# A change to a kernel

A Trainium2 kernel in Tile for eight cores. Each change is traced through the code before it is run; then its result is given, and at the end why.

## The reference

~~~python
import jax, jax.numpy as jnp
from jax import lax
import numpy as np
D_MODEL = 1024
BATCH = 1
SEQ = 2048
DEPTH = 1
HEAD_DIM = 64
CONV_HEADS = 6
CONV_DIM = CONV_HEADS * HEAD_DIM
FOURIER_HEADS = 4
FOURIER_DIM = FOURIER_HEADS * HEAD_DIM
POOL_WINDOWS = (2, 4, 8, 16)
POOL_GROUPS = len(POOL_WINDOWS)
POOL_GROUP_DIM = 96
POOL_DIM = POOL_GROUPS * POOL_GROUP_DIM
MIX_DIM = CONV_DIM + FOURIER_DIM + POOL_DIM
IN_PROJ_DIM = 3 * CONV_DIM + FOURIER_DIM + POOL_DIM
CONV_WIDTH = 3
D_FF = ((8 * D_MODEL // 3 + 255) // 256) * 256
EPS = 1e-6
kernel_name = "hybrid_conv_fourier_pool_encoder"
def rmsnorm(x, g):
    xf = x.astype(jnp.float32)
    y = xf * lax.rsqrt(jnp.mean(xf * xf, axis=-1, keepdims=True) + EPS)
    return (y * g.astype(jnp.float32)).astype(x.dtype)
def short_gated_conv(b_gate, c_gate, h, w_conv):
    u = c_gate * h
    up = jnp.pad(u, ((0, 0), (1, 1), (0, 0)))
    s = u.shape[1]
    conv = (w_conv[0] * up[:, 0:s] + w_conv[1] * up[:, 1:s + 1] + w_conv[2] * up[:, 2:s + 2])
    return b_gate * conv
def fourier_mix(u, w_f):
    b, s, _ = u.shape
    uh = u.astype(jnp.float32).reshape(b, s, FOURIER_HEADS, HEAD_DIM)
    f = jnp.real(jnp.fft.fft2(uh, axes=(1, 3), norm="ortho")).astype(u.dtype)
    y = jnp.einsum("bshd,hde->bshe", f, w_f)
    return y.reshape(b, s, FOURIER_DIM)
def multiscale_pool(u, w_p, scale):
    b, s, _ = u.shape
    ug = u.reshape(b, s, POOL_GROUPS, POOL_GROUP_DIM)
    uf = ug.astype(jnp.float32)
    cs = jnp.concatenate([jnp.zeros((b, 1, POOL_GROUPS, POOL_GROUP_DIM), jnp.float32),
                          jnp.cumsum(uf, axis=1)], axis=1)
    t = jnp.arange(s)
    outs = []
    for g, w in enumerate(POOL_WINDOWS):
        lo = jnp.clip(t - w // 2, 0, s)
        hi = jnp.clip(t + w // 2, 0, s)
        cnt = (hi - lo).astype(jnp.float32)[None, :, None]
        mean = (cs[:, hi, g] - cs[:, lo, g]) / cnt
        outs.append(mean - uf[:, :, g])
    pooled = jnp.stack(outs, axis=2).astype(u.dtype)
    y = jnp.einsum("bsgd,gde->bsge", pooled, w_p).reshape(b, s, POOL_DIM)
    return y * scale
def swiglu(x, w1, w3, w2):
    return (jax.nn.silu(x @ w1) * (x @ w3)) @ w2
def setup_float32(seed: int = 0) -> dict:
    key = jax.random.key(0)
    ks = jax.random.split(key, 16)
    f32 = jnp.float32
    nrm = lambda k, shape, fan: jax.random.normal(k, shape, f32) * (fan ** -0.5)
    return {
        "x": jax.random.normal(ks[0], (BATCH, SEQ, D_MODEL), f32),
        "g_mix": 1.0 + 0.02 * jax.random.normal(ks[1], (DEPTH, D_MODEL), f32),
        "w_in": nrm(ks[2], (DEPTH, D_MODEL, IN_PROJ_DIM), D_MODEL),
        "w_conv": nrm(ks[3], (DEPTH, CONV_WIDTH, CONV_DIM), CONV_WIDTH),
        "w_fourier": nrm(ks[4], (DEPTH, FOURIER_HEADS, HEAD_DIM, HEAD_DIM), HEAD_DIM),
        "w_pool": nrm(ks[5], (DEPTH, POOL_GROUPS, POOL_GROUP_DIM, POOL_GROUP_DIM), POOL_GROUP_DIM),
        "pool_scale": 1.0 + 0.02 * jax.random.normal(ks[6], (DEPTH, POOL_DIM), f32),
        "w_out": nrm(ks[7], (DEPTH, MIX_DIM, D_MODEL), MIX_DIM),
        "g_ffn": 1.0 + 0.02 * jax.random.normal(ks[8], (DEPTH, D_MODEL), f32),
        "w1": nrm(ks[9], (DEPTH, D_MODEL, D_FF), D_MODEL),
        "w3": nrm(ks[10], (DEPTH, D_MODEL, D_FF), D_MODEL),
        "w2": nrm(ks[11], (DEPTH, D_FF, D_MODEL), D_FF),
        "g_final": 1.0 + 0.02 * jax.random.normal(ks[12], (D_MODEL,), f32),
    }
def reference_float32(x, g_mix, w_in, w_conv, w_fourier, w_pool, pool_scale, w_out,
              g_ffn, w1, w3, w2, g_final):
    c0 = CONV_DIM
    for l in range(DEPTH):
        xn = rmsnorm(x, g_mix[l])
        z = xn @ w_in[l]
        b_gate = z[..., 0:c0]
        c_gate = z[..., c0:2 * c0]
        h = z[..., 2 * c0:3 * c0]
        u_f = z[..., 3 * c0:3 * c0 + FOURIER_DIM]
        u_p = z[..., 3 * c0 + FOURIER_DIM:]
        y_a = short_gated_conv(b_gate, c_gate, h, w_conv[l])
        y_b = fourier_mix(u_f, w_fourier[l])
        y_c = multiscale_pool(u_p, w_pool[l], pool_scale[l])
        y = jnp.concatenate([y_a, y_b, y_c], axis=-1)
        x = x + y @ w_out[l]
        x = x + swiglu(rmsnorm(x, g_ffn[l]), w1[l], w3[l], w2[l])
    return rmsnorm(x, g_final)
_drawn_inputs = setup_float32
def setup_float32(seed=0):
    import zlib
    import numpy as np
    out = dict(_drawn_inputs(seed))
    spreads = {}
    factors = {'g_mix': 2.682, 'pool_scale': 19.852, 'g_ffn': 20.891, 'g_final': 24.031}
    for name, (base, spread) in spreads.items():
        noise = np.random.default_rng([zlib.crc32(name.encode()), seed]).standard_normal(out[name].shape)
        drawn = base * np.exp(spread * noise) if base else spread * noise
        out[name] = __import__('jax').numpy.asarray(drawn.astype(out[name].dtype))
    for name, factor in factors.items():
        out[name] = (out[name] * factor).astype(out[name].dtype)
    return out
def setup_inputs():
    return {k: jnp.asarray(v).astype(jnp.bfloat16) for k, v in setup_float32(0).items()}
def reference(**inputs):
    out = reference_float32(**{k: v.astype(jnp.float32) for k, v in inputs.items()})
    return jax.tree.map(lambda v: v.astype(jnp.bfloat16), out)
~~~

## The kernel

This version passes the check below. Lines that stand in the diff are not repeated here, as marked.

~~~python
import numpy as np
import ml_dtypes
import concourse.bass as bass
import concourse.tile as tile
from concourse import mybir
from concourse.replica_groups import get_cc_xor_peer_info
BF = mybir.dt.bfloat16
F32 = mybir.dt.float32
AF = mybir.ActivationFunctionType
ALU = mybir.AluOpType
S, D, FF = 2048, 1024, 2816
NCORE = 8
# ... lines 13 to 32 stand in the diff
    cs = np.zeros((128, 256), np.float32)
    for h in range(2):
# ... lines 35 to 73 stand in the diff
    out = outs[0][0]
    pid = nc.partition_id()
    groups = [list(range(NCORE))]
    mm = nc.tensor.matmul
    V, A, G = nc.vector, nc.scalar, nc.gpsimd
    def after(inst, dep, sync=True):
        cls = mybir.DependencyClass.Sync if sync else mybir.DependencyClass.NoSync
        tc.add_manual_dep(
            inst.ins, dep.ins.name, mybir.DependencyInfo(cls, mybir.DependencyReason.DATA), reason="order"
        )
    with (
        tc.sbuf_pool(name="keep", bufs=1) as keep,
        tc.sbuf_pool(name="wff", bufs=1) as wff,
        tc.psum_pool(name="ps", bufs=8) as pp,
        tc.manual_schedule(engines={mybir.EngineType.PE, mybir.EngineType.SP}),
# ... lines 89 to 263 stand in the diff
            csb = s1.tile([128, 258], F32, name="csb", bufs=3)
# ... lines 265 to 278 stand in the diff
            t0 = s1.tile([128, 256], F32, name="t0", bufs=3)
            V.tensor_tensor(u[:], csbs[c][:], b[:, 0:258], ALU.mult)
            A.activation(t0[:], u[:, 0:256], AF.Copy, scale=prm[:, 16 + c : 17 + c])
# ... lines 282 to 402 stand in the diff
        fins, off = [], 0
        for i, (r0, n) in enumerate(chunks):
            w = D * n // 128
            fins.append(wff.tile([128, 7, w], BF, name=f"fin{i}", offset=off))
            off += 7 * w * 2
        gcm = tc.collective(replica_groups=groups, shared_outs=[f[:] for f in fins], sems=len(chunks))
        cc = gcm.__enter__()
        cc.wait_entry_barrier(synchronizes=[f[:] for f in fins])
        outv = out.rearrange("(r q) n -> r q n", r=8)
        def gather(i, src):
            r0, n = chunks[i]
            h = 128 // n
            w = D // h
            dst, sem = fins[i], cc.sems[i]
            last = i == len(chunks) - 1
            engs = [mybir.EngineType.Pool, mybir.EngineType.SP] + ([mybir.EngineType.Activation] if last else [])
            for arm in tc.SwitchCoreId(engs):
                rank = arm.logical % 8
                base = arm.logical - rank
                peer = [get_cc_xor_peer_info(base + r, r, node_id_4=arm.node_id_4) for r in range(8)]
                if rank:
                    cc.remote_dma(
                        dst[:, rank - 1, :],
                        src,
                        remote_sem=sem,
                        pid=peer[rank].peer_pid,
                        routing_id=peer[rank].peer_routing_id,
                        dma_engine_mask=peer[rank].peer_dma_mask,
                    )
                else:
                    nc.sync.dma_start(out[r0 : r0 + n, :].rearrange("q (j c) -> j q c", j=h), src)
                    total = sum(bin(p.peer_dma_mask).count("1") for p in peer[1:])
                    cc.wait_inc(sem, total, acquire=[dst[:]])
                    for j in range(h):
                        eng = A if last and j % 2 else nc.sync
                        eng.dma_start(
                            outv[1:8, r0 : r0 + n, w * j : w * j + w].rearrange("r q n -> q r n"),
                            dst[n * j : n * j + n],
                        )
        def finish(i, b):
            h = 128 // chunks[i][1]
            w = D // h
            c0 = 16 + 2 * i
            pc = bank()
            mm(pc[:, 0:1], comb[:, (h - 2) * 64 : (h - 2) * 64 + 128], st[:, c0 : c0 + 1], start=True, stop=True)
            A.activation(st[:, c0 + 1 : c0 + 2], pc[:, 0:1], AF.Sqrt, bias=epst[:])
            ob = s2.tile([128, w], BF, name=f"ob{i}")
            V.reciprocal(st[:, 26 + i : 27 + i], st[:, c0 + 1 : c0 + 2])
            V.scalar_tensor_tensor(ob[:], b[:, 0:w], st[:, 26 + i : 27 + i], gfin[h][:], ALU.mult, ALU.mult)
            gather(i, ob[:])
        prev = None
# ... lines 454 to 460 stand in the diff
                    mm(
                        b[n * j : n * j + n, 0:w],
# ... lines 463 to 474 stand in the diff
        gcm.__exit__(None, None, None)
        s2cm.__exit__(None, None, None)
~~~

## The check

Each version is built for the chip and then run in the instruction-level simulator with its race detector on. The run must end, and the outputs must be finite and agree with the reference within bounds. A version can fail by a data race, a semaphore race, a deadlock, NaN or inf, wrong values, a read of memory that it has not written, or a refusal by the build. The simulator fills memory that was never written with NaN and refuses most reads of bytes that still belong to an earlier tile. Tile gives a tile its slot at its first write; tiles of one tag take their slots in the order in which the code first writes them, while other ready work may be reordered; a deadlock over slots is found when the kernel is built.

## Change 1, to the kernel above

~~~diff
--- before.py
+++ after.py
@@ -13,20 +13,22 @@
 ROWS = S // NCORE
 EPS = 1e-6
 WINS = (2, 4, 8, 16)
-HALO = 8
-BAND = 136
 def input_shard_spec():
     return {}
 def _tables():
     bf = ml_dtypes.bfloat16
+    dft = np.zeros((NCORE, 128, 3072), np.float32)
     s = np.arange(1024)
-    dft = np.zeros((NCORE, 128, 8, 512), np.float32)
     for r in range(NCORE):
-        for par in range(2):
-            k = 256 * r + 2 * np.arange(128) + par
-            ph = 2 * np.pi * ((s[:, None] * k[None, :]) % S) / S
+        for cls in (0, 2):
+            k = 256 * r + 4 * np.arange(64) + cls
+            ph = 2 * np.pi * ((s[:512, None] * k[None, :]) % S) / S
             m = np.concatenate([np.cos(ph), np.sin(ph)], 1)
-            dft[r, :, :, 256 * par : 256 * par + 256] = m.reshape(8, 128, 256).transpose(1, 0, 2)
+            dft[r, :, 256 * cls : 256 * cls + 512] = m.reshape(4, 128, 128).transpose(1, 0, 2).reshape(128, 512)
+        k = 256 * r + 2 * np.arange(128) + 1
+        ph = 2 * np.pi * ((s[:, None] * k[None, :]) % S) / S
+        m = np.concatenate([np.cos(ph), np.sin(ph)], 1)
+        dft[r, :, 1024:] = m.reshape(8, 128, 256).transpose(1, 0, 2).reshape(128, 2048)
     c = np.arange(64)
     th = 2 * np.pi * ((c[:, None] * c[None, :]) % 64) / 64
     nrm = 1.0 / np.sqrt(S * 64.0)
@@ -35,39 +37,35 @@
         cs[64 * h : 64 * h + 64, 64 * h : 64 * h + 64] = np.cos(th) * nrm
         cs[64 * h : 64 * h + 64, 128 + 64 * h : 128 + 64 * h + 64] = -np.sin(th) * nrm
     small = np.concatenate([np.eye(128, dtype=np.float32), cs], 1)
-    band = np.zeros((NCORE, 128, 4, 2, BAND), np.float32)
-    bandh = np.zeros((NCORE, 16, 1032), np.float32)
-    bandh[:, :, 1024] = 1.0
-    bandh[0, :8, 1024] = 0.0
-    bandh[7, 8:, 1024] = 0.0
+    ptab = np.zeros((NCORE, 128, 56), np.float32)
+    ch = np.arange(384).reshape(3, 128).T
+    win = np.array(WINS)[ch // 96]
     for r in range(NCORE):
-        for g, w in enumerate(WINS):
-            full = np.zeros((272, 256), np.float32)
-            for t in range(256):
-                T = 256 * r + t
-                lo, hi = max(T - w // 2, 0), min(T + w // 2, S)
-                for q in range(lo, hi):
-                    full[q - 256 * r + 8, t] = 1.0 / (hi - lo)
-                full[t + 8, t] -= 1.0
-            band[r, :, g, 0] = full[8:136, 0:BAND]
-            band[r, :, g, 1] = full[136:264, 256 - BAND :]
-            bandh[r, 0:8, 256 * g : 256 * g + 256] = full[0:8]
-            bandh[r, 8:16, 256 * g : 256 * g + 256] = full[264:272]
+        for side in range(2):
+            for e in range(8):
+                T = 256 * r + 248 * side + e
+                cnt = np.minimum(T + win // 2, S) - np.maximum(T - win // 2, 0)
+                ptab[r, :, side * 8 + e : 48 : 16] = win / cnt
+        for j in range(3):
+            for i in range(2):
+                w = WINS[j + i]
+                ptab[r, :, 48 + 2 * j + i] = np.where(win[:, j] == w, 1.0 / w, 0.0)
+        ptab[r, :, 54] = 1.0
+    ptab[0, :8, 54] = 0.0
+    ptab[7, 8:16, 54] = 0.0
     return (
-        dft.reshape(NCORE * 128, 4096).astype(bf),
+        dft.reshape(NCORE * 128, 3072).astype(bf),
         small.astype(bf),
         np.concatenate([np.tile(np.eye(n, dtype=np.float32), (128 // n, 128 // n)) for n in (64, 32)], 1),
-        band.reshape(NCORE * 128, 8 * BAND).astype(bf),
-        bandh.reshape(NCORE * 16, 1032).astype(bf),
+        ptab.reshape(NCORE * 128, 56),
     )
 def kernel(tc: tile.TileContext, ins: dict, outs: list) -> None:
     nc = tc.nc
-    dft_np, small_np, comb_np, band_np, bandh_np = _tables()
+    dft_np, small_np, comb_np, ptab_np = _tables()
     dft_d = nc.inline_tensor(dft_np, name="dft_tab")
     small_d = nc.inline_tensor(small_np, name="small_tab")
     comb_d = nc.inline_tensor(comb_np, name="comb_tab")
-    band_d = nc.inline_tensor(band_np, name="band_tab")
-    bandh_d = nc.inline_tensor(bandh_np, name="bandh_tab")
+    ptab_d = nc.inline_tensor(ptab_np, name="pool_tab")
     x = ins["x"][0]
     w_in, w_out = ins["w_in"][0], ins["w_out"][0]
     w1, w3, w2 = ins["w1"][0], ins["w3"][0], ins["w2"][0]
@@ -89,175 +87,207 @@
     ):
         def bank(name="bank"):
             return pp.tile([128, 512], F32, name=name, tag="bank")
-        x1b = keep.tile([128, 2, D], BF, name="x1b")
-        xnT2 = keep.tile([128, 8, ROWS], BF, name="xnT2")
+        x1T = keep.tile([128, 8, ROWS], BF, name="x1T")
+        xg = keep.tile([128, 8, ROWS], BF, name="xg")
+        rb2 = keep.tile([128, ROWS], F32, name="rb2")
         ident = keep.tile([128, 128], BF, name="ident")
         comb = keep.tile([128, 256], F32, name="comb")
-        epst = keep.tile([128, 1], F32, name="epst")
         prm = keep.tile([128, 32], F32, name="prm")
         gfin = {h: keep.tile([128, D // h], BF, name=f"gfin{h}") for h in (2, 4)}
         st = keep.tile([128, 40], F32, name="st")
         neghalf = keep.tile([128, 1], F32, name="neghalf")
-        diag = keep.tile([128, 2, 128], BF, name="diag")
-        def rstd(dst, ss, n=128):
-            V.tensor_scalar(ss, ss, EPS, None, ALU.add)
-            G.tensor_tensor(dst, ss, neghalf[:n, :], ALU.pow)
+        epst = keep.tile([128, 1], F32, name="epst")
+        onesb = keep.tile([128, 128], BF, name="onesb")
         s1cm = tc.sbuf_pool(name="stage1", bufs=1)
         s1 = s1cm.__enter__()
         warm = s1.tile([128, 512], BF, name="warm", tag="wb1")
         V.memset(warm[:], 0.0)
         V.memset(neghalf[:], -0.5)
         V.memset(epst[:], EPS)
+        A.activation(st[:, 38:39], neghalf[:], AF.Square)
         ones = s1.tile([128, 128], F32, name="ones")
         V.memset(ones[:], 1.0)
+        V.memset(onesb[:], 1.0)
         xs = s1.tile([128, 2, D], BF, name="xs")
         xh = s1.tile([16, D], BF, name="xh")
         prow = s1.tile([8, 128], BF, name="prow")
-        prow2 = s1.tile([17, 128], BF, name="prow2")
-        pscr = s1.tile([4, 96], BF, name="pscr")
-        bandh = s1.tile([16, 1032], BF, name="bandh")
-        A.dma_start(ident[:], small_d[:, 0:128])
-        A.dma_start(prow[:], ins["g_mix"].rearrange("o (k p) -> (o k) p", p=128))
+        prow2 = s1.tile([20, 128], BF, name="prow2")
+        ptab = s1.tile([128, 56], F32, name="ptab")
+        wf = s1.tile([128, 8, 256], BF, name="wf", tag="wf")
+        wp = s1.tile([128, 8, 384], BF, name="wp")
+        wbt = [s1.tile([128, 8, 384], BF, name=f"wb{i}", tag=f"wb{i}") for i in range(3)]
+        wpbd = s1.tile([128, 3, 384], BF, name="wpbd")
+        wfb = s1.tile([128, 2, 128], BF, name="wfb")
+        cs = s1.tile([128, 256], BF, name="cs")
+        w_in_v = w_in.rearrange("(k p) n -> p k n", p=128)
+        A.dma_start(wf[:, 0:4, :], w_in_v[:, 0:4, 1152:1408])
+        G.dma_start(ident[:], small_d[:, 0:128])
+        G.dma_start(prow[:], ins["g_mix"].rearrange("o (k p) -> (o k) p", p=128))
         for t in range(2):
             nc.sync.dma_start(xs[:, t, :], x[bass.ds(pid * ROWS + 128 * t, 128), :])
         A.dma_start(xh[0:8, :], x[bass.ds(((pid + 7) % 8) * ROWS + 248, 8), :])
         A.dma_start(xh[8:16, :], x[bass.ds(((pid + 1) % 8) * ROWS, 8), :])
-        A.dma_start(bandh[:], bandh_d[bass.ds(pid * 16, 16), :])
-        wf = s1.tile([128, 8, 256], BF, name="wf", tag="wf")
-        wp = s1.tile([128, 8, 384], BF, name="wp")
-        wbt = [s1.tile([128, 8, 384], BF, name=f"wb{i}", tag=f"wb{i}") for i in range(3)]
-        w_in_v = w_in.rearrange("(k p) n -> p k n", p=128)
-        nc.sync.dma_start(wf[:], w_in_v[:, :, 1152:1408])
-        nc.sync.dma_start(wp[:], w_in_v[:, :, 1408:1792])
-        band = s1.tile([128, 4, 2, BAND], BF, name="band")
-        nc.sync.dma_start(
-            band[:], band_d[bass.ds(pid * 128, 128), :].rearrange("p (g a b) -> p g a b", g=4, a=2)
-        )
+        nc.sync.dma_start(wf[:, 4:8, :], w_in_v[:, 4:8, 1152:1408])
+        for q in range(2):
+            nc.sync.dma_start(wp[:, 4 * q : 4 * q + 4, :], w_in_v[:, 4 * q : 4 * q + 4, 1408:1792])
+        A.dma_start(ptab[:], ptab_d[bass.ds(pid * 128, 128), :])
         nc.sync.dma_start(wbt[1][:], w_in_v[:, :, 384:768])
-        wpl = s1.tile([96, 4, 96], BF, name="wpl")
-        nc.sync.dma_start(wpl[:], ins["w_pool"][0].rearrange("g d e -> d g e"))
+        G.memset(wpbd[:], 0.0)
+        G.memset(wfb[:], 0.0)
+        wpv = ins["w_pool"][0]
+        for g in range(4):
+            a = 96 * g
+            while a < 96 * g + 96:
+                e = min(96 * g + 96, (a // 128 + 1) * 128)
+                i = a // 128
+                G.dma_start(
+                    wpbd[a - 128 * i : e - 128 * i, i, 96 * g : 96 * g + 96], wpv[g, a - 96 * g : e - 96 * g, :]
+                )
+                a = e
         nc.sync.dma_start(prow2[0:8, :], ins["g_ffn"].rearrange("o (k p) -> (o k) p", p=128))
         nc.sync.dma_start(prow2[8:17, :], ins["w_conv"][0].rearrange("w (k p) -> (w k) p", p=128))
-        nc.sync.dma_start(pscr[:], ins["pool_scale"].rearrange("o (k p) -> (o k) p", p=96))
+        nc.sync.dma_start(prow2[17:20, :], ins["pool_scale"].rearrange("o (k p) -> (o k) p", p=128))
         nc.sync.dma_start(wbt[2][:], w_in_v[:, :, 768:1152])
-        wfb = s1.tile([128, 2, 128], BF, name="wfb")
-        G.memset(wfb[:], 0.0)
-        wfv = ins["w_fourier"][0].rearrange("(c h) d e -> h d c e", h=2)
-        for h in range(2):
-            nc.sync.dma_start(wfb[64 * h : 64 * h + 64, :, 64 * h : 64 * h + 64], wfv[h])
-        nc.sync.dma_start(wbt[0][:], w_in_v[:, :, 0:384])
-        cs = s1.tile([128, 256], BF, name="cs")
-        nc.sync.dma_start(cs[:], small_d[:, 128:384])
-        nc.sync.dma_start(comb[:], comb_d[:, :])
         wb_ = bank()
         for i in range(8):
             mm(wb_[:], warm[:, 0:128], warm[:], start=True, stop=True)
         pt = bank()
         mm(pt[:, 0:8], prow[:], ident[0:8, 0:8], start=True, stop=True)
         V.tensor_copy(prm[:, 0:8], pt[:, 0:8])
+        xT = s1.tile([128, 8, ROWS], BF, name="xT")
         xnT = s1.tile([128, 8, 272], BF, name="xnT")
-        xhT = s1.tile([128, 8, 16], BF, name="xhT")
-        junk = s1.tile([128, D], BF, name="junk")
+        junk = s1.tile([128, D], BF, name="junk", tag="M")
         dg = s1.tile([128, 2, 128], F32, name="dg")
         dgh = s1.tile([16, 16], F32, name="dgh")
+        def rstd(dst, ss, n=128):
+            V.tensor_scalar(ss, ss, EPS, None, ALU.add)
+            G.tensor_tensor(dst, ss, neghalf[:n, :], ALU.pow)
+        tb = []
+        for t in range(2):
+            for q in range(2):
+                b = bank()
+                tb.append(b)
+                for i in range(4):
+                    k = 4 * q + i
+                    mm(b[:, 128 * i : 128 * i + 128], xs[:, t, 128 * k : 128 * k + 128], ident[:], start=True, stop=True)
+                if (t, q) == (0, 1):
+                    for i in range(4):
+                        A.activation(
+                            xnT[:, 4 + i, 8:136], b[:, 128 * i : 128 * i + 128], AF.Copy, scale=prm[:, 4 + i : 5 + i]
+                        )
+                else:
+                    V.tensor_tensor(
+                        xnT[:, 4 * q : 4 * q + 4, 8 + 128 * t : 136 + 128 * t],
+                        b[:].rearrange("p (k n) -> p k n", n=128),
+                        prm[:, 4 * q : 4 * q + 4].unsqueeze(2).to_broadcast([128, 4, 128]),
+                        ALU.mult,
+                    )
         for t in range(2):
             A.activation(junk[:], xs[:, t, :], AF.Square, scale=1.0 / 32, accum_out=st[:, t : t + 1])
             rstd(st[:, 4 + t : 5 + t], st[:, t : t + 1])
+        A.activation(junk[0:16, :], xh[:], AF.Square, scale=1.0 / 32, accum_out=st[0:16, 2:3])
+        rstd(st[0:16, 6:7], st[0:16, 2:3], 16)
+        V.tensor_scalar(st[0:16, 7:8], st[0:16, 6:7], ptab[0:16, 54:55], None, ALU.mult)
+        V.tensor_scalar(dgh[:], ident[0:16, 0:16], st[0:16, 7:8], None, ALU.mult)
+        for t in range(2):
             V.tensor_scalar(dg[:, t, :], ident[:], st[:, 4 + t : 5 + t], None, ALU.mult)
             for q in range(2):
-                b = bank()
-                for i in range(4):
-                    k = 4 * q + i
-                    mm(b[:, 128 * i : 128 * i + 128], xs[:, t, 128 * k : 128 * k + 128], ident[:], start=True, stop=True)
-                V.tensor_tensor(
-                    xnT[:, 4 * q : 4 * q + 4, 8 + 128 * t : 136 + 128 * t],
-                    b[:].rearrange("p (k n) -> p k n", n=128),
-                    prm[:, 4 * q : 4 * q + 4].unsqueeze(2).to_broadcast([128, 4, 128]),
-                    ALU.mult,
+                V.tensor_copy(
+                    xT[:, 4 * q : 4 * q + 4, 128 * t : 128 * t + 128], tb[2 * t + q][:].rearrange("p (k n) -> p k n", n=128)
                 )
-        A.activation(junk[0:16, :], xh[:], AF.Square, scale=1.0 / 32, accum_out=st[0:16, 2:3])
-        rstd(st[0:16, 6:7], st[0:16, 2:3], 16)
-        V.tensor_scalar(st[0:16, 7:8], st[0:16, 6:7], bandh[:, 1024:1025], None, ALU.mult)
-        V.tensor_scalar(dgh[:], ident[0:16, 0:16], st[0:16, 7:8], None, ALU.mult)
-        b = bank()
+        U = s1.tile([128, 2, 256], BF, name="U")
+        every = s1.tile([128, 8, 512], BF, name="every", tag="every")
+        hb, ub0, ub1 = bank(), bank(), bank()
+        ub = (ub0, ub1)
+        for t in range(2):
+            for k in range(8):
+                mm(ub[t][:, 0:256], xnT[:, k, 8 + 128 * t : 136 + 128 * t], wf[:, k, :], start=k == 0, stop=k == 7)
+            U_i = V.tensor_scalar(U[:, t, :], ub[t][:, 0:256], st[:, 4 + t : 5 + t], None, ALU.mult)
         for k in range(8):
-            mm(b[:, 16 * k : 16 * k + 16], xh[:, 128 * k : 128 * k + 128], ident[0:16, 0:16], start=True, stop=True)
-        V.tensor_tensor(
-            xhT[:],
-            b[:, 0:128].rearrange("p (k n) -> p k n", n=16),
-            prm[:, 0:8].unsqueeze(2).to_broadcast([128, 8, 16]),
-            ALU.mult,
-        )
-        G.tensor_copy(xnT[:, :, 0:8], xhT[:, :, 0:8])
-        G.tensor_copy(xnT[:, :, 264:272], xhT[:, :, 8:16])
-        U = s1.tile([128, 2, 256], BF, name="U")
-        every = s1.tile([128, 8, 512], BF, name="every")
-        for t in range(2):
-            b = bank()
-            for k in range(8):
-                mm(b[:, 0:256], xnT[:, k, 8 + 128 * t : 136 + 128 * t], wf[:, k, :], start=k == 0, stop=k == 7)
-            V.tensor_scalar(U[:, t, :], b[:, 0:256], st[:, 4 + t : 5 + t], None, ALU.mult)
+            mm(hb[:, 16 * k : 16 * k + 16], xh[:, 128 * k : 128 * k + 128], ident[0:16, 0:16], start=True, stop=True)
+        for side in range(2):
+            V.tensor_tensor(
+                xnT[:, :, 264 * side : 264 * side + 8],
+                hb[:, 0:128].rearrange("p (k n) -> p k n", n=16)[:, :, 8 * side : 8 * side + 8],
+                prm[:, 0:8].unsqueeze(2).to_broadcast([128, 8, 8]),
+                ALU.mult,
+            )
         with tc.collective(replica_groups=groups, shared_outs=[every[:]], sems=1) as cc:
             cc.remote_dma_broadcast_einops(
                 every[:], U[:].rearrange("p a b -> p (a b)"), remote_sem=cc.sems[0], repeat="R p f -> S p R f"
             )
             cc.wait_inc(cc.sems[0], 16, acquire=[every[:]])
+        def proj(w, c, lo, n):
+            b = bank()
+            for k in range(8):
+                mm(b[:, 0:n], w[:, k, 128 * c : 128 * c + 128], xnT[:, k, lo : lo + n], start=k == 0, stop=k == 7)
+            return b
+        pb = [proj(wp, c, 0, 272) for c in range(3)]
         rb = s1.tile([128, 2, 272], F32, name="rb")
         b = bank()
-        mm(b[:, 256:272], ones[0:16, :], dgh[:], start=True, stop=True)
         for t in range(2):
             mm(b[:, 128 * t : 128 * t + 128], ones[:], dg[:, t, :], start=True, stop=True)
+        mm(b[:, 256:272], ones[0:16, :], dgh[:], start=True, stop=True)
         A.copy(rb[:, 0, 8:264], b[:, 0:256])
         A.copy(rb[:, 0, 0:8], b[:, 256:264])
         A.copy(rb[:, 0, 264:272], b[:, 264:272])
         A.activation(rb[:, 1, :], rb[:, 0, :], AF.Square)
-        upr = s1.tile([128, 2, 384], BF, name="upr")
-        uph = s1.tile([16, 384], BF, name="uph")
-        for t in range(2):
-            b = bank()
-            for k in range(8):
-                mm(b[:, 0:384], xnT[:, k, 8 + 128 * t : 136 + 128 * t], wp[:, k, :], start=k == 0, stop=k == 7)
-            hold = A.activation(upr[:, t, :], b[:, 0:384], AF.Copy, scale=st[:, 4 + t : 5 + t])
-        b = bank()
-        for k in range(8):
-            mm(b[0:16, 0:384], xhT[:, k, :], wp[:, k, :], start=k == 0, stop=k == 7)
-        A.activation(uph[:], b[0:16, 0:384], AF.Copy, scale=st[0:16, 7:8])
-        dft = s1.tile([128, 8, 512], BF, name="dft")
-        d = nc.sync.dma_start(dft[:], dft_d[bass.ds(pid * 128, 128), :].rearrange("p (k n) -> p k n", n=512))
-        after(d, hold)
-        wo = s1.tile([128, 5, D], BF, name="wo")
-        wop = s1.tile([96, 4, D], BF, name="wop")
-        nc.sync.dma_start(wo[:], w_out[0:640, :].rearrange("(k p) n -> p k n", p=128))
-        nc.sync.dma_start(wop[:], w_out[640:1024, :].rearrange("(k p) n -> p k n", p=96))
+        upT = s1.tile([128, 3, 272], F32, name="upT")
+        for c in range(3):
+            V.tensor_tensor(upT[:, c, :], pb[c][:, 0:272], rb[:, 0, :], ALU.mult)
+        S2 = s1.tile([128, 3, 272], F32, name="S2")
+        S4 = s1.tile([128, 3, 272], F32, name="S4")
+        S8 = s1.tile([128, 2, 272], F32, name="S8")
+        S16 = s1.tile([128, 272], F32, name="S16")
+        M = s1.tile([128, 3, ROWS], F32, name="M", tag="M")
+        poolT = s1.tile([128, 3, ROWS], BF, name="poolT")
+        V.tensor_tensor(S2[:, :, 1:272], upT[:, :, 0:271], upT[:, :, 1:272], ALU.add)
+        V.tensor_tensor(S4[:, :, 2:271], S2[:, :, 1:270], S2[:, :, 3:272], ALU.add)
+        V.tensor_tensor(S8[:, :, 4:269], S4[:, 1:3, 2:267], S4[:, 1:3, 6:271], ALU.add)
+        G.tensor_tensor(S16[:, 8:264], S8[:, 1, 4:260], S8[:, 1, 12:268], ALU.add)
+        mid = slice(8, 264)
+        for j, (lo, hi) in enumerate(
+            ((S2[:, 0, mid], S4[:, 0, mid]), (S4[:, 1, mid], S8[:, 0, mid]), (S8[:, 1, mid], S16[:, mid]))
+        ):
+            A.activation(M[:, j, :], lo, AF.Copy, scale=ptab[:, 48 + 2 * j : 49 + 2 * j])
+            V.scalar_tensor_tensor(M[:, j, :], hi, ptab[:, 49 + 2 * j : 50 + 2 * j], M[:, j, :], ALU.mult, ALU.add)
+        for side in range(2):
+            V.tensor_tensor(
+                M[:, :, 248 * side : 248 * side + 8],
+                M[:, :, 248 * side : 248 * side + 8],
+                ptab[:, 0:48].rearrange("p (j s e) -> p j s e", s=2, e=8)[:, :, side, :],
+                ALU.mult,
+            )
+        V.tensor_tensor(poolT[:], M[:], upT[:, :, mid], ALU.subtract)
+        wfv = ins["w_fourier"][0].rearrange("(c h) d e -> h d c e", h=2)
+        d = nc.sync.dma_start(wbt[0][:], w_in_v[:, :, 0:384])
+        after(d, U_i)
+        for h in range(2):
+            nc.sync.dma_start(wfb[64 * h : 64 * h + 64, :, 64 * h : 64 * h + 64], wfv[h])
+        nc.sync.dma_start(cs[:], small_d[:, 128:384])
+        wo = s1.tile([128, 8, D], BF, name="wo")
+        wov = w_out.rearrange("(k p) n -> p k n", p=128)
+        nc.sync.dma_start(wo[:, 0:3, :], wov[:, 0:3, :])
+        dft = s1.tile([128, 3072], BF, name="dft")
+        nc.sync.dma_start(dft[:], dft_d[bass.ds(pid * 128, 128), :])
+        nc.sync.dma_start(wo[:, 5:8, :], wov[:, 5:8, :])
+        nc.sync.dma_start(wo[:, 3:5, :], wov[:, 3:5, :])
         w1t, w3t = [], []
         w1v = w1.rearrange("(k p) n -> p k n", p=128)
         w3v = w3.rearrange("(k p) n -> p k n", p=128)
-        for j in range(11):
-            a = wff.tile([128, 8, 256], BF, name=f"w1_{j}", offset=8192 * j)
-            c = wff.tile([128, 8, 256], BF, name=f"w3_{j}", offset=8192 * j + 4096)
-            nc.sync.dma_start(a[:], w1v[:, :, 256 * j : 256 * j + 256])
-            nc.sync.dma_start(c[:], w3v[:, :, 256 * j : 256 * j + 256])
-            w1t.append(a)
-            w3t.append(c)
+        def load13(pool, j, **kw):
+            for nm, v, l in (("w1", w1v, w1t), ("w3", w3v, w3t)):
+                a = pool.tile([128, 8, 256], BF, name=f"{nm}_{j}", **{k: v0 + 4096 * (nm == "w3") for k, v0 in kw.items()})
+                nc.sync.dma_start(a[:], v[:, :, 256 * j : 256 * j + 256])
+                l.append(a)
+        for j in range(9):
+            load13(wff, j, offset=8192 * j)
+        nc.sync.dma_start(comb[:], comb_d[:, :])
         for h, gt in gfin.items():
             n, w = 128 // h, D // h
             for i in range(h):
                 nc.sync.dma_start(gt[n * i : n * i + n, :], ins["g_final"][w * i : w * i + w].partition_broadcast(n))
-        poolT = s1.tile([96, 4, ROWS], BF, name="poolT")
-        yc = s1.tile([96, 4, ROWS], BF, name="yc")
-        for g in range(4):
-            b = bank()
-            sl = slice(96 * g, 96 * g + 96)
-            mm(b[0:96, 0:BAND], upr[:, 0, sl], band[:, g, 0, :], start=True, stop=False, skip_group_check=True)
-            mm(b[0:96, 256 - BAND : 256], upr[:, 1, sl], band[:, g, 1, :], start=False, stop=False, skip_group_check=True)
-            mm(b[0:96, 0:256], uph[:, sl], bandh[:, 256 * g : 256 * g + 256], start=False, stop=True, skip_group_check=True)
-            A.copy(poolT[:, g, :], b[0:96, 0:256])
         ya = s1.tile([128, 3, ROWS], BF, name="ya")
-        def proj(w, c, lo, n):
-            b = bank()
-            for k in range(8):
-                mm(b[:, 0:n], w[:, k, 128 * c : 128 * c + 128], xnT[:, k, lo : lo + n], start=k == 0, stop=k == 7)
-            return b
         csbs, t0s = [], []
         for c in range(3):
             b = proj(wbt[1], c, 7, 258)
@@ -265,14 +295,8 @@
             V.tensor_tensor(csb[:], b[:, 0:258], rb[:, 1, 7:265], ALU.mult)
             csbs.append(csb)
         pt = bank()
-        mm(pt[:, 0:17], prow2[:], ident[0:17, 0:17], start=True, stop=True)
-        mm(pt[0:96, 32:36], pscr[:], ident[0:4, 0:4], start=True, stop=True)
-        V.tensor_copy(prm[:, 8:25], pt[:, 0:17])
-        V.tensor_copy(prm[0:96, 25:29], pt[0:96, 32:36])
-        for g in range(4):
-            b = bank()
-            mm(b[0:96, 0:256], wpl[:, g, :], poolT[:, g, :], start=True, stop=True)
-            A.activation(yc[:, g, :], b[0:96, 0:256], AF.Copy, scale=prm[0:96, 25 + g : 26 + g])
+        mm(pt[:, 0:20], prow2[:], ident[0:20, 0:20], start=True, stop=True)
+        V.tensor_copy(prm[:, 8:28], pt[:, 0:20])
         for c in range(3):
             b = proj(wbt[2], c, 7, 258)
             u = s1.tile([128, 258], F32, name="u", bufs=2)
@@ -282,121 +306,135 @@
             V.scalar_tensor_tensor(t0[:], u[:, 1:257], prm[:, 19 + c : 20 + c], t0[:], ALU.mult, ALU.add)
             V.scalar_tensor_tensor(t0[:], u[:, 2:258], prm[:, 22 + c : 23 + c], t0[:], ALU.mult, ALU.add)
             t0s.append(t0)
-        Mcs = s1.tile([128, 2, 2, 128], BF, name="Mcs")
-        for c in range(2):
-            b = bank()
-            for i in range(2):
-                mm(b[:, 128 * i : 128 * i + 128], cs[:, 128 * i : 128 * i + 128], wfb[:, c, :], start=True, stop=True)
-            A.copy(Mcs[:, c, :, :], b[:, 0:256].rearrange("p (i n) -> p i n", n=128))
         for c in range(3):
             b = proj(wbt[0], c, 8, 256)
             V.tensor_tensor(t0s[c][:], t0s[c][:], rb[:, 0, 8:264], ALU.mult)
             V.tensor_tensor(ya[:, c, :], t0s[c][:], b[:, 0:256], ALU.mult)
+        Mcs = s1.tile([128, 2, 2, 128], BF, name="Mcs")
+        for c in range(2):
+            b = bank()
+            for i in range(2):
+                mm(b[:, 128 * i : 128 * i + 128], cs[:, 128 * i : 128 * i + 128], wfb[:, c, :], start=True, stop=True)
+            A.copy(Mcs[:, c, :, :], b[:, 0:256].rearrange("p (i n) -> p i n", n=128))
+        yc = s1.tile([128, 3, ROWS], BF, name="yc")
+        for jo in range(3):
+            b = bank()
+            src = [ji for ji in range(3) if abs(ji - jo) < 2]
+            for ji in src:
+                mm(b[:, 0:256], wpbd[:, ji, 128 * jo : 128 * jo + 128], poolT[:, ji, :], start=ji == src[0], stop=ji == src[-1])
+            A.activation(yc[:, jo, :], b[:, 0:256], AF.Copy, scale=prm[:, 25 + jo : 26 + jo])
+        yb = s1.tile([128, 2, ROWS], BF, name="yb")
+        yk = [ya[:, c, :] for c in range(3)] + [yb[:, c, :] for c in range(2)] + [yc[:, c, :] for c in range(3)]
+        ob_ = [bank() for _ in range(4)]
+        def oproj(d, ks, first=False, last=False):
+            for k in ks:
+                mm(
+                    ob_[d // 2][:, 256 * (d % 2) : 256 * (d % 2) + 256],
+                    wo[:, k, 128 * d : 128 * d + 128],
+                    yk[k],
+                    start=first and k == ks[0] and d % 2 == 0,
+                    stop=last and k == ks[-1],
+                    skip_group_check=True,
+                )
         Up = s1.tile([128, 4, 512], BF, name="Up", tag="wf")
         Um = s1.tile([128, 4, 512], BF, name="Um", tag="wb1")
-        for i in range(2):
-            sl = slice(2 * i, 2 * i + 2)
-            V.tensor_tensor(Up[:, sl], every[:, 2 * i : 2 * i + 2, :], every[:, 4 + 2 * i : 6 + 2 * i, :], ALU.add)
-        for i in range(2):
-            sl = slice(2 * i, 2 * i + 2)
-            V.tensor_tensor(Um[:, sl], every[:, 2 * i : 2 * i + 2, :], every[:, 4 + 2 * i : 6 + 2 * i, :], ALU.subtract)
-        yb = s1.tile([128, 2, ROWS], BF, name="yb")
-        PQ = [s1.tile([128, 2, 128, 2], BF, name=f"PQ{c}") for c in range(2)]
-        for par, src in enumerate((Up, Um)):
-            for c in range(2):
-                b = bank()
-                for kt in range(8):
+        Ue = s1.tile([128, 2, 2, 512], BF, name="Ue", tag="wb2")
+        V.tensor_tensor(Um[:, 0:2], every[:, 0:2, :], every[:, 4:6, :], ALU.subtract)
+        V.tensor_tensor(Um[:, 2:4], every[:, 2:4, :], every[:, 6:8, :], ALU.subtract)
+        V.tensor_tensor(Up[:, 0:2], every[:, 0:2, :], every[:, 4:6, :], ALU.add)
+        V.tensor_tensor(Up[:, 2:4], every[:, 2:4, :], every[:, 6:8, :], ALU.add)
+        V.tensor_tensor(Ue[:, 0], Up[:, 0:2], Up[:, 2:4], ALU.add)
+        V.tensor_tensor(Ue[:, 1], Up[:, 0:2], Up[:, 2:4], ALU.subtract)
+        for d in range(8):
+            oproj(d, (0, 1, 2), first=True)
+        PQ = [s1.tile([128, 2, 64, 4], BF, name=f"PQ{c}") for c in range(2)]
+        for c in range(2):
+            b = bank()
+            for kt in range(8):
+                o = (kt % 2) * 256 + 128 * c
+                mm(
+                    b[:, 256:512],
+                    Um[:, kt // 2, o : o + 128],
+                    dft[:, 1024 + 256 * kt : 1280 + 256 * kt],
+                    start=kt == 0,
+                    stop=kt == 7,
+                )
+            for h in range(2):
+                for kt in range(4):
                     o = (kt % 2) * 256 + 128 * c
                     mm(
-                        b[:, 0:256],
-                        src[:, kt // 2, o : o + 128],
-                        dft[:, kt, 256 * par : 256 * par + 256],
+                        b[:, 128 * h : 128 * h + 128],
+                        Ue[:, h, kt // 2, o : o + 128],
+                        dft[:, 512 * h + 128 * kt : 512 * h + 128 * kt + 128],
                         start=kt == 0,
-                        stop=kt == 7,
+                        stop=kt == 3,
                     )
-                A.copy(PQ[c][:, :, :, par], b[:, 0:256].rearrange("p (i n) -> p i n", n=128))
-        def terms(t, n):
-            rs, ns = slice(128 * t, 128 * t + 128), slice(512 * n, 512 * n + 512)
-            r = [(ya[:, c, rs], wo[:, c, ns]) for c in range(3)]
-            r += [(yc[:, g, rs], wop[:, g, ns]) for g in range(4)]
-            return r + [(yb[:, c, rs], wo[:, 3 + c, ns]) for c in range(2)]
-        def run(b, tm, i0, i1):
-            for i in range(i0, i1):
-                mm(b[:], tm[i][0], tm[i][1], start=i == 0, stop=i == len(tm) - 1)
-        def fourier_out():
-            for c in range(2):
-                b = bank()
-                for i in range(2):
-                    mm(b[:, 0:256], Mcs[:, c, i, :], PQ[c][:, i].rearrange("p a b -> p (a b)"), start=i == 0, stop=i == 1)
-                A.copy(yb[:, c, :], b[:, 0:256])
-        def resid(b, t, n):
-            ns = slice(512 * n, 512 * n + 512)
-            V.tensor_tensor(x1b[:, t, ns], b[:], xs[:, t, ns], ALU.add)
-            A.activation(
-                junk[:, 0:512], x1b[:, t, ns], AF.Square, scale=1.0 / 32, accum_out=st[:, 8 + 2 * t + n : 9 + 2 * t + n]
+            A.copy(
+                PQ[c][:].rearrange("p i m (a b) -> p i (m a) b", b=2)[:, :, :, 1],
+                b[:, 256:512].rearrange("p (i n) -> p i n", n=128),
             )
-        def norm2(t):
-            V.tensor_scalar(st[:, 12 + t : 13 + t], st[:, 8 + 2 * t : 9 + 2 * t], st[:, 9 + 2 * t : 10 + 2 * t], EPS, ALU.add, ALU.add)
-            G.tensor_tensor(st[:, 14 + t : 15 + t], st[:, 12 + t : 13 + t], neghalf[:], ALU.pow)
-            V.tensor_scalar(diag[:, t, :], ident[:], st[:, 14 + t : 15 + t], None, ALU.mult)
-        def trans2(t):
-            for q in range(2):
-                b = bank()
-                for i in range(4):
-                    k = 4 * q + i
-                    mm(b[:, 128 * i : 128 * i + 128], x1b[:, t, 128 * k : 128 * k + 128], diag[:, t, :], start=True, stop=True)
-                V.tensor_tensor(
-                    xnT2[:, 4 * q : 4 * q + 4, 128 * t : 128 + 128 * t],
-                    b[:].rearrange("p (k n) -> p k n", n=128),
-                    prm[:, 8 + 4 * q : 12 + 4 * q].unsqueeze(2).to_broadcast([128, 4, 128]),
-                    ALU.mult,
-                )
-        T = {(t, n): terms(t, n) for t in range(2) for n in range(2)}
-        b00, b01 = bank(), bank()
-        run(b00, T[0, 0], 0, 7)
-        fourier_out()
-        run(b01, T[0, 1], 0, 7)
-        run(b00, T[0, 0], 7, 9)
-        resid(b00, 0, 0)
-        run(b01, T[0, 1], 7, 9)
-        resid(b01, 0, 1)
-        norm2(0)
-        b10 = bank()
-        run(b10, T[1, 0], 0, 9)
-        resid(b10, 1, 0)
-        b11 = bank()
-        run(b11, T[1, 1], 0, 5)
-        trans2(0)
-        run(b11, T[1, 1], 5, 9)
-        resid(b11, 1, 1)
-        norm2(1)
+            for h in range(2):
+                A.copy(PQ[c][:, :, :, 2 * h], b[:, 128 * h : 128 * h + 128].rearrange("p (i n) -> p i n", n=64))
+        for d in range(8):
+            oproj(d, (5, 6, 7))
+        for c in range(2):
+            b = bank()
+            for i in range(2):
+                mm(b[:, 0:256], Mcs[:, c, i, :], PQ[c][:, i].rearrange("p a b -> p (a b)"), start=i == 0, stop=i == 1)
+            A.copy(yb[:, c, :], b[:, 0:256])
+        sq = s1.tile([128, 4, 512], BF, name="sq", tag="every")
+        for dp in range(4):
+            for d in (2 * dp, 2 * dp + 1):
+                oproj(d, (3, 4), last=True)
+            dd = slice(2 * dp, 2 * dp + 2)
+            V.tensor_tensor(x1T[:, dd, :], ob_[dp][:].rearrange("p (k n) -> p k n", n=256), xT[:, dd, :], ALU.add)
+            for d in (2 * dp, 2 * dp + 1):
+                A.activation(xg[:, d, :], x1T[:, d, :], AF.Copy, scale=prm[:, 8 + d : 9 + d])
+            x1v = x1T[:, dd, :].rearrange("p k n -> p (k n)")
+            V.tensor_tensor(sq[:, dp, :], x1v, x1v, ALU.mult)
+            if dp % 2:
+                V.tensor_tensor(sq[:, dp, :], sq[:, dp, :], sq[:, dp - 1, :], ALU.add)
+        V.tensor_tensor(sq[:, 1, :], sq[:, 1, :], sq[:, 3, :], ALU.add)
+        def up_mm(f, k, b):
+            j, o = f // 2, 128 * (f % 2)
+            for i, w in enumerate((w1t, w3t)):
+                mm(b[:, 256 * i : 256 * i + 256], w[j][:, k, o : o + 128], xg[:, k, :], start=k == 0 and i == 0, stop=k == 7, skip_group_check=True)
+        NF = 3
+        fb = [bank() for _ in range(NF)]
+        for k in range(8):
+            for f in range(NF):
+                up_mm(f, k, fb[f])
+        b = bank()
+        for h in range(2):
+            mm(b[:, 0:256], onesb[:], sq[:, 1, 256 * h : 256 * h + 256], start=h == 0, stop=h == 1)
+        A.activation(rb2[:], b[:, 0:256], AF.Sqrt, scale=1.0 / D, bias=epst[:])
+        V.reciprocal(rb2[:], rb2[:])
         s1cm.__exit__(None, None, None)
         s2cm = tc.sbuf_pool(name="stage2", bufs=1, reuse_waits="tile")
         s2 = s2cm.__enter__()
         hT = s2.tile([128, 22, ROWS], BF, name="hT")
         w2t = []
+        for j in range(9, 11):
+            load13(s2, j)
         for j in range(11):
             a = s2.tile([128, 2, D], BF, name=f"w2_{j}")
             nc.sync.dma_start(a[:], w2[256 * j : 256 * j + 256, :].rearrange("(k p) n -> p k n", p=128))
             w2t.append(a)
-        def up(f, r0, n):
-            b = bank()
-            j, o = f // 2, 128 * (f % 2)
-            for i, w in enumerate((w1t, w3t)):
-                for k in range(8):
-                    mm(b[:, 256 * i : 256 * i + n], w[j][:, k, o : o + 128], xnT2[:, k, r0 : r0 + n], start=k == 0, stop=k == 7)
+        def up_out(f, b):
+            ab = s2.tile([128, 2, 256], F32, name="ab", bufs=3)
+            V.tensor_tensor(
+                ab[:], b[:].rearrange("p (i n) -> p i n", n=256), rb2[:].unsqueeze(1).to_broadcast([128, 2, 256]), ALU.mult
+            )
             sg = s2.tile([128, 256], F32, name="sg", bufs=3)
-            A.activation(sg[:, 0:n], b[:, 0:n], AF.Silu)
-            V.tensor_tensor(hT[:, f, r0 : r0 + n], sg[:, 0:n], b[:, 256 : 256 + n], ALU.mult)
-        NF = 4
+            A.activation(sg[:], ab[:, 0, :], AF.Silu)
+            V.tensor_tensor(hT[:, f, :], sg[:], ab[:, 1, :], ALU.mult)
         for f in range(NF):
-            up(f, 0, 128)
-        trans2(1)
-        up(NF, 0, 128)
-        for f in range(NF + 1):
-            up(f, 128, 128)
-        for f in range(NF + 1, 22):
-            up(f, 0, 256)
+            up_out(f, fb[f])
+        for f in range(NF, 22):
+            b = bank()
+            for k in range(8):
+                up_mm(f, k, b)
+            up_out(f, b)
         chunks = [(0, 64), (64, 64), (128, 64), (192, 32), (224, 32)]
         A.activation(st[0:1, 36:37], epst[0:1, :], AF.Sqrt)
         junk2 = s2.tile([128, 512], BF, name="junk2")
@@ -454,7 +492,6 @@
         for i, (r0, n) in enumerate(chunks):
             h = 128 // n
             w = D // h
-            t, q0 = r0 // 128, r0 % 128
             b = bank()
             for f in range(22):
                 for j in range(h):
@@ -463,12 +500,23 @@
                         hT[:, f, r0 : r0 + n],
                         w2t[f // 2][:, f % 2, w * j : w * j + w],
                         start=f == 0,
-                        stop=False,
+                        stop=f == 21,
+                        skip_group_check=True,
                     )
+                if f == 1:
+                    kk = 8 // h
+                    for k in range(kk):
+                        for j in range(h):
+                            mm(
+                                b[n * j : n * j + n, 128 * k : 128 * k + 128],
+                                x1T[:, kk * j + k, r0 : r0 + n],
+                                ident[:],
+                                start=False,
+                                stop=False,
+                                skip_group_check=True,
+                            )
                 if f == 4 and prev:
                     finish(*prev)
-            for j in range(h):
-                mm(b[n * j : n * j + n, 0:w], ident[:, q0 : q0 + n], x1b[:, t, w * j : w * j + w], start=False, stop=True)
             A.activation(junk2[:, 0:w], b[:, 0:w], AF.Square, scale=1.0 / 32, accum_out=st[:, 16 + 2 * i : 17 + 2 * i])
             prev = (i, b)
         finish(*prev)
~~~

### Trace

1. The diff, hunk by hunk.
- Tables: dft goes from 4096 to 3072 columns; `ptab` [128,56] fp32 replaces band/bandh.
- keep: `x1T`, `xg`, `rb2`, `onesb` replace `x1b`, `xnT2`, `diag`.
- Stage 1 loads: `wpbd`, `ptab`, 20-row `prow2`, split `wf`/`wp`. Tag M joins `junk` and `M`; tag every joins `every` and `sq`.
- Transposes keep four banks `tb`; then `ub0`, `ub1`, `hb`.
- Pooling moves to window sums `S2..S16` on V/G.
- SP order: `wbt[0]` after `U_i`; wff holds 9 pairs instead of 11.
- Fourier adds `Ue` (tag wb2) and PQ as [128,2,64,4].
- Output projection is transposed into four banks `ob_`; `up_mm`/`up_out` apply a late `rb2`.
- Stage 2 loads the last two pairs; the residual enters at `f == 1`.

2. DFT table and fold. `every[:,R,256t+c]` holds s=256R+128t+p. `Up` and `Um` combine s with s+1024. `Ue[:,0]`, `Ue[:,1]` are Up(s)±Up(s+512). For k=0 mod 4 the phase at 512 is +1, for k=2 mod 4 it is -1, so h=0,1 match cls 0,2. `256 * cls` puts cls 2 at column 512, and the reader uses `512 * h + 128 * kt`: last trip 512+384..1024. Odd columns start at 1024 and the last trip ends at 1024+2048=3072. kt=3 reads R=1, t=1, s=384+p. Correct.

3. PQ interleave. The token is k=4m+q. Odd n=0..127 has k=2n+1; `(m a) b` at b=1 gives q=2a+1, n=2m+a. Even classes write q=2h with 64 columns each for cos and sin. All four q are written, so reading `PQ` whole meets no NaN.

4. PQ bank bits. Columns 256:512 finish eight matmuls, then h=0 starts at columns 0:128. Does that start destroy the odd result? The Trainium skill (PSUM) says first_mm clears bits and not data; the odd group gets no later accumulation. Likewise h=1 after h=0. Closed.

5. Pool sums. upT column p is T=256r+p-8. S2[p]=u[p-1]+u[p]; S4[p]=S2[p-1]+S2[p+1] covers p-2..p+1; S8 covers p-4..p+3; S16 covers p-8..p+7. These equal [T-w/2,T+w/2). Written ranges are S2 1:272, S4 2:271, S8 4:269, S16 8:264. Reads are S2 1:270 and 3:272, S4 2:267 and 6:271, S8 4:260 and 12:268, and mid 8:264: all inside. No unwritten column is touched.

6. Pool weights. Chunk 0 has windows 2,4; chunk 1 has 4,8; chunk 2 has 8,16, matching `WINS[j + i]`. `S8[:, 0]` is chunk 1, `S8[:, 1]` chunk 2. The edge factor win/cnt lies at column 16j+8side+e; the reader's `(j s e)` agrees. The halo mask `ptab[0:16, 54:55]` zeroes rows 0:8 on core 0 and 8:16 on core 7, hence rb, hence upT there.

7. `wpbd`. g=1 splits into rows 96:128 of chunk 0 (w_pool rows 0:32) and rows 0:64 of chunk 1 (rows 32:96). Zeros come from `G.memset(wpbd[:], 0.0)` before the DMAs, with Tile ordering the overlap. The pairs with `abs(ji - jo) < 2` include every block that crosses. `yk` order conv, Fourier, pool equals rows 0:384, 384:640, 640:1024 of `wo`. prow2 rows 17:20 arrive as prm 25:28, the `25 + jo` used.

8. Tags. M's first write waits for `junk`, whose last write is `junk[0:16, :]`; earlier in the code. `Ue` follows the projections of `wbt[2]`; `Um` follows `wbt[1]`; `Up` follows `wf`. `sq` takes `every`'s slot: could a remote write still arrive there? `cc.wait_inc(cc.sems[0], 16, acquire=[every[:]])` precedes the V reads that release it, and no second broadcast goes to `every`. Closed.

9. PSUM slots. First writes: wb_, pt, tb0..3, ub0, ub1 fill eight; `hb` needs wb_'s, free after warm matmuls. The three `pb` tiles need pt (copied to prm) and then released tb or ub tiles. The xT copies on V need only tb, and `U` needs ub plus st; neither needs a later PE result. Later: four `ob_` plus PQ and yb banks at most two or so. Then three `fb`, and one more for the norm: 4+3+1=8. The `fb` banks are held until rb2, whose matmul comes on PE after them but needs only `sq` and one bank. No cycle.

10. SP order. `after(d, U_i)` holds `wbt[0]` and everything behind. U needs xs, wf, ident, prow: all issued earlier or on other queues. wbt[1] waits on warm's matmuls, which need a memset only. Stage 2 DMAs wait on stage 1 readers, whose loads come earlier in SP order. No deadlock.

11. Accumulation in `ob_`. Even d, k=0 starts and clears the whole bank; odd d finds clear bits and overwrites, then k=1,2 add. Later passes with ks (5,6,7) and (3,4) have start false and add. In `up_mm`, i=0,k=0 starts and i=1,k=0 overwrites; each f has its own bank. Correct under the skill's PSUM rule.

12. Second norm. `sq` ends with sq[:,1] holding all four pairs; halves h=0,1 add in one group with `onesb`, giving the sum over 1024 features on every partition. Sqrt with scale 1/D and bias, then reciprocal. The gain is in `xg` through prm 8+d, and both products are scaled in `ab` before Silu. Does bf16 squaring hurt? Roundings near 2^-9 per term average out; small. The adds are ordinary tensor operations, not an accumulate into low precision.

13. Residual at `f == 1`. Lhs `x1T[:, kk * j + k, r0 : r0 + n]` times ident gives [n,128] for feature 128(kk*j+k). For h=2, kk=4, w=512; for h=4, kk=2, w=256: columns fit exactly. All `start=f == 0` matmuls come before, so bits are set and the add happens. Quadrants of different j are disjoint. `stop=f == 21` ends it.

14. Operands. Each V instruction has at most one PSUM input (`hb`, `pb`, `ob_`, `b`), the limit in the skill's PSUM page. G touches only SBUF in S16, memsets and pow. Two-SBUF-input operations start at partition 0. A and V both read tb[1]; Tile orders same-bank access of two engines.

15. Space. Stage 1 sums to about 115,912 bytes per partition, keep 12,584, wff 73,728: 202,224 of about 212,800 usable, margin about 10 KiB. Stage 2 is about 87,040, less than stage 1. The fins need 28,672 bytes of wff, over pairs 0..3, as before; `wait_entry_barrier` still synchronizes them.

16. Weighing. No fault was met. The riskiest new access is `sq` in `every`'s slot, closed by the `wait_inc` with `acquire=[every[:]]`; next is the bank count of eight around `fb`, closed by the independence of `sq` from those banks. The remaining risk is numerical rounding from the extra bf16 folds, and builder behaviour not visible. The forecast is a pass.

Verdict before the run: it passes the check (chance of passing: 85 in 100).

### Result

The version passed the check.

## Why change 1 passed

A near version gave wrong values:

~~~text
AssertionError: relative error 4.817962e-01 > 2e-2
assert 0.4817962245628555 < 0.02
~~~

From that version to this one:

~~~diff
--- before.py
+++ after.py
@@ -333,5 +333,5 @@
                     wo[:, k, 128 * d : 128 * d + 128],
                     yk[k],
-                    start=first and k == ks[0],
+                    start=first and k == ks[0] and d % 2 == 0,
                     stop=last and k == ks[-1],
                     skip_group_check=True,
@@ -399,5 +399,5 @@
             j, o = f // 2, 128 * (f % 2)
             for i, w in enumerate((w1t, w3t)):
-                mm(b[:, 256 * i : 256 * i + 256], w[j][:, k, o : o + 128], xg[:, k, :], start=k == 0, stop=k == 7, skip_group_check=True)
+                mm(b[:, 256 * i : 256 * i + 256], w[j][:, k, o : o + 128], xg[:, k, :], start=k == 0 and i == 0, stop=k == 7, skip_group_check=True)
         NF = 3
         fb = [bank() for _ in range(NF)]
~~~

The easiest place to break is accumulation in banks that two groups share. `ob_[d // 2]` holds an even d in columns 0:256 and an odd d in 256:512. `up_mm` puts the w1 and w3 products in the two halves of one bank and alternates them at every k.

The deciding rule is the Trainium skill's PSUM page: a start clears the written bits of the whole bank on the quadrants written, not the data, and a later matmul without start overwrites where the bit is clear.

Here `and d % 2 == 0` and `and i == 0` leave one start per bank. The second group finds its bits clear, overwrites once, then adds.

The near version started both halves. In `oproj`, the odd d's start cleared the even d's bits, so the pass `(5, 6, 7)` overwrote the even d's sum over `(0, 1, 2)`: the conv part was lost for half of the features. In `up_mm`, the i=1 start at k=0 cleared i=0's bits, so k=1 overwrote the w1 product of k=0. Finite sums with missing terms fit the reported relative error 4.817962e-01 against the bound 2e-2. How much each line contributed alone is not run. `skip_group_check=True` stands on both calls in both versions; the printed failure is the numerical comparison.

On a chip. No chip run of this version is shown, and a pass in the simulator leaves that open.

The trace in hindsight. Step 11 decided it: it followed the even and odd d through `oproj` and the two i through `up_mm`, and rested on the PSUM page's rule for start, which is exactly what the near version violated. One sentence of step 12 is false: it says that the adds are not an accumulate into low precision, but `sq` is a `BF` tile, so each `ALU.add` into it rounds its partial sum to bf16, and only the matmul with `onesb` sums in fp32. The pass shows that this rounding stayed within the bounds. Recounted with each slot padded to 32 bytes, stage 1 at 116,032, keep at 12,640 and wff at 73,728 give 202,400 bytes, and stage 2 gives 87,040. The pass settles, for this checker, the doubts about the eight banks around `fb`, the reuse of `every` by `sq`, the SP order behind `after(d, U_i)` and the bf16 rounding, on which step 12 offered only an estimate. Step 16 ranked `sq` as the riskiest access; the near run shows the shared-bank starts were a sharper risk, though step 11 had already closed them.

To carry over. When a change puts two accumulation groups in halves of one PSUM bank and interleaves them or returns to them later, check that only the first matmul issued in that bank and those quadrants carries start, because each further start makes the other group's next matmul overwrite its partial sum.
